# A change to a kernel

A Trainium2 kernel in Tile for eight cores. Each change is traced through the code before it is run; then its result is given, and at the end why.

## The inputs

From the reference program:

~~~python
D_MODEL = 1024
BATCH = 1
SEQ = 1024
DEPTH = 1
CHUNK = 64
SGU_CHUNK = 128
SGU_WIDTH = D_MODEL // 2
SGU_GROUPS = 4
SGU_GROUP_DIM = SGU_WIDTH // SGU_GROUPS
MLSTM_WIDTH = D_MODEL // 2
MLSTM_HEADS = 4
MLSTM_V_DIM = MLSTM_WIDTH // MLSTM_HEADS
MLSTM_QK_DIM = MLSTM_V_DIM // 2
QK_TOTAL = MLSTM_HEADS * MLSTM_QK_DIM
CONV_WIDTH = 4
MIX_WIDTH = SGU_WIDTH + MLSTM_WIDTH
IN_WIDTH = 2 * SGU_WIDTH + 2 * QK_TOTAL + 2 * MLSTM_WIDTH + 2 * MLSTM_HEADS
D_FF = ((8 * D_MODEL // 3 + 127) // 128) * 128
EPS = 1e-6
kernel_name = "hybrid_sgu_mlstm_macaron_block"
_drawn_inputs = setup_float32
def setup_float32(seed: int = 0) -> dict:
    key = jax.random.key(0)
    ks = jax.random.split(key, 24)
    def nrm(k, shape, scale):
        return jax.random.normal(k, shape, jnp.float32) * scale
    return {
        "x": nrm(ks[0], (BATCH, SEQ, D_MODEL), 1.0),
        "ffn1_norm": 1.0 + nrm(ks[1], (DEPTH, D_MODEL), 0.02),
        "ffn1_w_gate": nrm(ks[2], (DEPTH, D_MODEL, D_FF), D_MODEL ** -0.5),
        "ffn1_w_up": nrm(ks[3], (DEPTH, D_MODEL, D_FF), D_MODEL ** -0.5),
        "ffn1_w_down": nrm(ks[4], (DEPTH, D_FF, D_MODEL), D_FF ** -0.5),
        "mix_norm": 1.0 + nrm(ks[5], (DEPTH, D_MODEL), 0.02),
        "w_in": nrm(ks[6], (DEPTH, D_MODEL, IN_WIDTH), D_MODEL ** -0.5),
        "sgu_ln_g": 1.0 + nrm(ks[7], (DEPTH, SGU_WIDTH), 0.02),
        "sgu_ln_b": nrm(ks[8], (DEPTH, SGU_WIDTH), 0.02),
        "sgu_w": nrm(ks[9], (DEPTH, SGU_GROUPS, SGU_CHUNK, SGU_CHUNK), SGU_CHUNK ** -0.5),
        "sgu_b": 1.0 + nrm(ks[10], (DEPTH, SGU_GROUPS, SGU_CHUNK), 0.1),
        "conv_w": nrm(ks[11], (DEPTH, CONV_WIDTH, 2 * QK_TOTAL), CONV_WIDTH ** -0.5),
        "conv_b": nrm(ks[12], (DEPTH, 2 * QK_TOTAL), 0.02),
        "igate_b": nrm(ks[13], (DEPTH, MLSTM_HEADS), 0.1),
        "fgate_b": jnp.linspace(3.0, 6.0, MLSTM_HEADS, dtype=jnp.float32)[None, :]
                    + nrm(ks[14], (DEPTH, MLSTM_HEADS), 0.1),
        "mh_norm": 1.0 + nrm(ks[15], (DEPTH, MLSTM_WIDTH), 0.02),
        "w_out": nrm(ks[16], (DEPTH, MIX_WIDTH, D_MODEL), MIX_WIDTH ** -0.5),
        "ffn2_norm": 1.0 + nrm(ks[17], (DEPTH, D_MODEL), 0.02),
        "ffn2_w_gate": nrm(ks[18], (DEPTH, D_MODEL, D_FF), D_MODEL ** -0.5),
        "ffn2_w_up": nrm(ks[19], (DEPTH, D_MODEL, D_FF), D_MODEL ** -0.5),
        "ffn2_w_down": nrm(ks[20], (DEPTH, D_FF, D_MODEL), D_FF ** -0.5),
        "final_norm": 1.0 + nrm(ks[21], (D_MODEL,), 0.02),
    }
def setup_float32(seed=0):
    import zlib
    import numpy as np
    out = dict(_drawn_inputs(seed))
    spreads = {}
    factors = {'ffn1_norm': 5.295,
     'mix_norm': 3.153,
     'sgu_ln_g': 89.904,
     'sgu_ln_b': 94.918,
     'conv_b': 37.14,
     'igate_b': 200.0,
     'mh_norm': 200.0,
     'ffn2_norm': 36.043,
     'final_norm': 20.845,
     'sgu_b': 14.236}
    for name, (base, spread) in spreads.items():
        noise = np.random.default_rng([zlib.crc32(name.encode()), seed]).standard_normal(out[name].shape)
        drawn = base * np.exp(spread * noise) if base else spread * noise
        out[name] = __import__('jax').numpy.asarray(drawn.astype(out[name].dtype))
    for name, factor in factors.items():
        out[name] = (out[name] * factor).astype(out[name].dtype)
    return out
def setup_inputs():
    return {k: jnp.asarray(v).astype(jnp.bfloat16) for k, v in setup_float32(0).items()}
~~~

## The kernel

This version passes the check below. Parts that the changes do not touch are left out, as marked.

~~~python
import numpy as np
import ml_dtypes
from concourse import mybir, bass
from concourse.libnrt import (
    get_dma_mask_from_physical,
    PhysicalAddress,
    logical_to_physical_core_id,
)
BF = mybir.dt.bfloat16
F32 = mybir.dt.float32
ALU = mybir.AluOpType
ACTF = mybir.ActivationFunctionType
AX = mybir.AxisListType
POOL = mybir.EngineType.Pool
EPS = 1e-6
NT = 11
# ... lines 17 to 24 left out
def _peer(arm, r):
    lg = arm.logical - arm.logical % 8 + r
    ph = logical_to_physical_core_id(lg, arm.node_id_4)
    pa = PhysicalAddress.from_phys(ph, node_id=arm.node_id_4)
    return pa, get_dma_mask_from_physical(arm.pa.phys, ph)
def kernel(tc, ins, outs):
    nc = tc.nc
    out = outs[0]
    def after(inst, other, why):
        tc.add_manual_dep(
            inst.ins,
            other.ins.name,
# ... lines 37 to 63 left out
    cb_d = nc.inline_tensor(cb_np, name="cbd")
# ... lines 65 to 70 left out
    ) as psum:
        def T(shape, dt, name, tag=None, bufs=1):
            if tag:
                return pool.tile(shape, dt, name=name, tag=tag, bufs=bufs)
            return pool.tile(shape, dt, name=name)
        cnt = [0]
        def PS(dt=F32):
            cnt[0] += 1
            n = "p%d" % cnt[0]
            if dt == F32:
                return psum.tile([128, 512], F32, name=n, tag="ps")
            return psum.tile([128, 1024], BF, name=n, tag="ps")
# ... lines 83 to 85 left out
        cb = T([128, 384], BF, "cb")
        ident, negm, ones = cb[:, 0:128], cb[:, 128:256], cb[:, 256:384]
        idf = T([4, 4], F32, "idf")
        tab = T([128, 32], F32, "tab")
        e4 = T([4, 132], F32, "e4")
        nsel = T([4, 768], BF, "nsel")
        half = T([128, 8], F32, "half")
        wg_ = T([128, 8, 1408], BF, "wg_")
        wu_ = T([128, 8, 1408], BF, "wu_")
        wd_ = T([128, NT, 1024], BF, "wd_")
        win = T([128, 8, 2568], BF, "win")
        hff = T([128, NT, 256], BF, "hff")
        recvP = T([128, 1024], BF, "recvP")
        halo = T([128, 8, 12], BF, "halo")
# ... lines 100 to 111 stand in the diff
            d = nc.sync.dma_start(out=o, in_=i)
            if len(wdma) >= 2:
                after(d, wdma[-2], "pace")
            if gate is not None:
                after(d, gate, "gate")
            wdma.append(d)
            return d
        def bc(dst, src):
            nc.sync.dma_start(out=dst, in_=src.partition_broadcast(128))
        def gload(name, src):
            g = T([128, 1024], BF, name, "gbt", 2)
            bc(g[:], src)
            return g
        def strided(dst, src):
            nc.sync.dma_start(
                out=dst, in_=src.rearrange("(c p) -> p c", p=128),
# ... lines 128 to 141 stand in the diff
            lambda: nc.sync.dma_start(
                out=tab[:], in_=tab_d[bass.ds(pid, 1), :, :].rearrange("o p c -> (o p) c")),
            lambda: nc.sync.dma_start(out=sgw[:], in_=ins["sgu_w"][0].rearrange("g t s -> t g s")),
            lambda: nc.sync.dma_start(out=idf[:], in_=idf_d[:, :]),
            lambda: nc.sync.dma_start(out=e4[:], in_=e4_d[:, :]),
            lambda: nc.sync.dma_start(out=nsel[:], in_=nsel_d[:, :]),
            lambda: nc.sync.dma_start(out=igb[:, 0:1], in_=ins["igate_b"][0].rearrange("(h o) -> h o", o=1)),
            lambda: nc.sync.dma_start(out=igb[:, 1:2], in_=ins["fgate_b"][0].rearrange("(h o) -> h o", o=1)),
            lambda: strided(cw[:, :, 0], ins["conv_w"][0, 0]),
            lambda: strided(cw[:, :, 1], ins["conv_w"][0, 1]),
            lambda: strided(cw[:, :, 2], ins["conv_w"][0, 2]),
            lambda: strided(cw[:, :, 3], ins["conv_w"][0, 3]),
            lambda: strided(cw[:, :, 4], ins["conv_b"][0]),
            lambda: strided(lng[:], ins["sgu_ln_g"][0]),
            lambda: bc(lnb[:], ins["sgu_ln_b"][0]),
            lambda: bc(bsb[:], ins["sgu_b"][0].rearrange("g t -> (g t)")),
            lambda: bc(mhn[:], ins["mh_norm"][0]),
        ]
        def ffn_w(f, gates=None, extra=()):
            gates = gates or {}
            extra = list(extra)
            G, U, Dn = (ins[f + s][0] for s in ("_w_gate", "_w_up", "_w_down"))
            j0 = 0
            for ci, w in enumerate((2, 3, 3, 3)):
                c = slice(j0 * 128, (j0 + w) * 128)
                for dst, src in ((wg_, G), (wu_, U)):
                    wload(
# ... lines 169 to 172 left out
                    if ci > 0:
                        for _ in range(2):
# ... lines 175 to 177 left out
            k0 = 0
            for ci, w in enumerate((4, 4, 3)):
                wload(
                    wd_[:, k0 : k0 + w, :],
                    Dn[k0 * 128 : (k0 + w) * 128, :].rearrange(
                        "(k p) c -> p k c", p=128
                    ),
                    gates.get(4 + ci),
                )
                for _ in range(2):
                    if extra:
                        extra.pop(0)()
                k0 += w
        ffn_w("ffn1", extra=small)
        gm = gload("gm", ins["mix_norm"][0])
        WI = ins["w_in"][0]
        def win_load(c0, c1, gate=None):
# ... lines 195 to 205 stand in the diff
            v = T([128, w], F32, name + "v")
            nc.gpsimd.tensor_scalar(v[:], ss, 1.0 / n, eps, ALU.mult, ALU.add)
            r = T([128, w], F32, name + "r")
            nc.gpsimd.tensor_tensor(r[:], v[:], half[:, 0:w], ALU.pow)
            return r
        def norm_begin(name):
            return (
                T([128, 2], F32, name + "ss"),
                T([128, 1024], F32, name + "xg", "xg"),
                name,
            )
        def norm_half(st, xin, g, n):
            ss, xg, _ = st
            c = slice(n * 512, n * 512 + 512)
            nc.scalar.activation(sqj[:, c], xin[:, c], ACTF.Square, accum_out=ss[:, n : n + 1])
            nc.vector.tensor_tensor(xg[:, c], xin[:, c], g[:, c], ALU.mult)
# ... lines 222 to 236 stand in the diff
                    nc.tensor.transpose(
                        pt[:, k * 128 : k * 128 + 128],
                        xn[:, kk * 128 : kk * 128 + 128],
                        ident,
                    )
                src = pt[:, 0:512].rearrange("p (k t) -> p k t", k=4)
                if q == 0:
                    nc.scalar.copy(dst[:, 0:4, :], src)
                else:
                    nc.vector.tensor_copy(dst[:, 4:8, :], src)
        NS = 4
        def ffn_mm(p, j, o, t0, t1):
            c = slice(j * 128, j * 128 + 128)
            for w, oo in ((wg_, 0), (wu_, 256)):
# ... lines 251 to 260 left out
        def ffn_act(name, p, j):
            sg = pool.tile([128, 256], F32, name=name + "sg%d" % j, tag="sg", bufs=2)
            nc.scalar.activation(sg[:], p[:, 0:256], ACTF.Silu)
            nc.vector.tensor_tensor(hff[:, j, :], sg[:], p[:, 256:512], ALU.mult)
        def ffn_up(name):
            ps = []
            for j in range(NS):
                p = PS()
# ... lines 269 to 273 left out
            for j in range(NS, NT):
                p = PS()
                ffn_mm(p, j, 0, 0, 2)
                ffn_act(name, p, j)
        def ffn_down(b, n):
            p = PS()
            for k in range(NT):
                nc.tensor.matmul(
                    p[:],
                    hff[:, k, b * 128 : b * 128 + 128],
                    wd_[:, k, n * 512 : n * 512 + 512],
                    start=(k == 0),
                    stop=(k == NT - 1),
# ... lines 287 to 293 stand in the diff
                    cc.remote_dma(
                        dst, src, remote_sem=sem, pid=arm.pa.pnc ^ 1,
                        routing_id=arm.pa.rid, dma_engine_mask=0xFFFF,
                    )
                return cc.wait_inc(sem, 16, acquire=[dst])
            def ffn(name, resid, sems, dst, nst, g, xr):
                ffn_up(name)
                sp = T([128, 1024], BF, name + "sp", "xpp")
                for n in range(2):
                    c = slice(n * 512, n * 512 + 512)
                    p = ffn_down(1, n)
                    nc.vector.tensor_copy(sp[:, n * 512 : n * 512 + 256], p[:, 0:256])
                    nc.scalar.copy(sp[:, n * 512 + 256 : n * 512 + 512], p[:, 256:512])
# ... lines 307 to 316 stand in the diff
                    norm_half(nst, dst, g, n)
                return w
            sta = norm_begin("n1a")
            for n in range(2):
                norm_half(sta, xo, g1, n)
            norm_T(sta, xT[:, 0, :, :])
            stb = norm_begin("n1b")
            for n in range(2):
                norm_half(stb, xpp, g1, n)
            norm_T(stb, xT[:, 1, :, :])
            diag = T([128, 4, 5, 128], BF, "diag")
            for c in range(4):
                nc.gpsimd.tensor_tensor(
                    diag[:, c, :, :],
                    ident.unsqueeze(1).to_broadcast([128, 5, 128]),
                    cw[:, c, :].unsqueeze(2).to_broadcast([128, 5, 128]),
                    ALU.mult,
                )
            gb = T([4, 2], F32, "gb")
            nc.gpsimd.tensor_copy(gb[:, 0:1], igb[:, 0:1])
            nc.gpsimd.tensor_scalar(gb[:, 1:2], igb[:, 1:2], -1.0, None, ALU.mult)
            lngf = T([128, 4], F32, "lngf")
            nc.gpsimd.tensor_copy(lngf[:], lng[:])
            mhh = T([128, 512], BF, "mhh")
# ... lines 341 to 346 stand in the diff
            st2 = norm_begin("n2")
# ... lines 348 to 356 stand in the diff
            for gi in (1, 0):
                c = 2560 + 4 * gi
                for k in range(8):
                    nc.tensor.matmul(
                        pg[0:4, gi * 128 : gi * 128 + 128], win[:, k, c : c + 4],
                        hT[:, k, :], start=(k == 0), stop=(k == 7),
                    )
            qkr = T([128, 4, 132], BF, "qkr")
            pr = PS()
            for c in (2, 3, 0, 1):
                for k in range(8):
                    nc.tensor.matmul(
                        pr[:, c * 128 : c * 128 + 128],
                        win[:, k, 1024 + c * 128 : 1152 + c * 128],
                        hT[:, k, :], start=(k == 0), stop=(k == 7),
                    )
# ... lines 373 to 378 stand in the diff
                halo[:], hs[:].rearrange("p k t -> p (k t)"),
                remote_sem=s[2], repeat="R p c -> S p R c",
# ... lines 381 to 408 stand in the diff
                start=True, stop=True,
            )
            for j in range(3):
                nc.tensor.transpose(pst[:, 8 + 4 * j : 12 + 4 * j], rows[:, j, :], idf[:])
            sv = T([128, 20], F32, "sv")
            nc.vector.tensor_copy(sv[:], pst[:, 0:20])
            acol, bcol, mcol = sv[:, 8:12], sv[:, 12:16], sv[:, 16:20]
            inc = cc.remote_dma_broadcast_einops(
# ... lines 417 to 443 stand in the diff
                    nc.tensor.matmul(
                        pc[:, c * 128 : c * 128 + 128], diag[:, ch, 4, :], ones,
                        start=True, stop=False,
                    )
                    for j in (3, 2, 1, 0):
                        nc.tensor.matmul(
# ... lines 450 to 499 stand in the diff
            nc.vector.tensor_reduce(mz[:], t3[:], AX.X, ALU.max)
# ... lines 501 to 532 stand in the diff
                nc.tensor.matmul(pe_[:, c], nsel[:, c], Mt[:], start=True, stop=False)
                nc.tensor.matmul(pe_[:, c], ident, negm, start=False, stop=True)
            ps2 = PS()
            for p_ in range(2):
                c = slice(p_ * 128, p_ * 128 + 128)
# ... lines 538 to 544 stand in the diff
            S2 = T([128, 256], BF, "S2")
# ... lines 546 to 710 stand in the diff
            gf = gload("gf", ins["final_norm"][:])
            x3f = T([128, 1024], F32, "x3f", "x1")
            stf = norm_begin("nf")
            ffn("f2", x2, s[6:8], x3f, stf, gf, x2)
            rf = norm_rstd(stf)
# ... lines 716 to 722 stand in the diff
                cc.remote_dma(
                    allx[:, me, :], y[:], remote_sem=s[8 if me < 4 else 9], pid=pa.pnc,
                    routing_id=pa.rid, dma_engine_mask=mask,
                )
                if me == 0:
                    cc.wait_inc(s[8], 64, acquire=[allx[:, 0:4, :]])
                    cc.wait_inc(s[9], 32, acquire=[allx[:, 4:8, :]])
        for h in range(2):
            nc.sync.dma_start(
                out=out[0, h * 512 : h * 512 + 512].rearrange("(r p) f -> p r f", r=4),
                in_=allx[:, h * 4 : h * 4 + 4], cond=(pid == 0), cond_hint=True,
            )
~~~

## The check

Each version is built for the chip and then run in the instruction-level simulator with its race detector on. The run must end, and the outputs must be finite and agree with the reference within bounds. A version can fail by a data race, a semaphore race, a deadlock, NaN or inf, wrong values, a read of memory that it has not written, or a refusal by the build. The simulator fills memory that was never written with NaN and refuses most reads of bytes that still belong to an earlier tile. Tile gives a tile its slot at its first write; tiles of one tag take their slots in the order in which the code first writes them, while other ready work may be reordered; a deadlock over slots is found when the kernel is built.

## Change 1, to the kernel above

~~~diff
--- before.py
+++ after.py
@@ -100,12 +100,14 @@
         stg = T([128, 8, 8], F32, "stg")
         cst = T([128, 8, 258], BF, "cst")
         allx = T([128, 8, 1024], BF, "allx")
-        nc.scalar.preload_act_table(ACTF.Silu)
+        wz = T([128, 512], BF, "wz")
+        nc.vector.memset(wz[:], 0.0)
         nc.vector.memset(half[:], -0.5)
         nc.gpsimd.memset(allx[:, 0:3, :], 0.0)
         nc.vector.memset(allx[:, 3:8, :], 0.0)
+        nc.sync.dma_start(out=cb[:], in_=cb_d[:, :])
+        apid = nc.scalar.partition_id()
         pid = nc.sync.partition_id()
-        apid = nc.scalar.partition_id()
         hb = apid % 2
         wdma = []
         def wload(o, i, gate=None):
@@ -128,14 +130,14 @@
                 allow_slow_non_contiguous=True,
             )
         nc.scalar.dma_start(out=xo[:], in_=ins["x"][0, bass.ds(hb * 128, 128), :])
+        g1 = gload("g1", ins["ffn1_norm"][0])
         nc.scalar.dma_start(out=xpp[:], in_=ins["x"][0, bass.ds(128 - hb * 128, 128), :])
-        g1 = gload("g1", ins["ffn1_norm"][0])
-        nc.sync.dma_start(out=cb[:], in_=cb_d[:, :])
-        sgw = T([128, 4, 128], BF, "sgw", "tsgw")
+        nc.scalar.preload_act_table(ACTF.Silu)
+        sgw = T([128, 4, 128], BF, "sgw", "tW")
         cw = T([128, 4, 5], BF, "cw")
         lng = T([128, 4], BF, "lng")
-        lnb = T([128, 512], BF, "lnb", "tlnb")
-        bsb = T([128, 512], BF, "bsb", "tbsb")
+        lnb = T([128, 512], BF, "lnb", "tE")
+        bsb = T([128, 512], BF, "bsb", "tyb")
         mhn = T([128, 512], BF, "mhn", "tmhn")
         igb = T([4, 2], BF, "igb")
         small = [
@@ -195,11 +197,19 @@
             return wload(
                 win[:, :, c0:c1], WI[:, c0:c1].rearrange("(k p) c -> p k c", p=128), gate
             )
-        win_load(2048, 2568)
-        win_load(1024, 1536)
-        win_load(1536, 2048)
-        win_load(512, 1024)
-        win_load(0, 512)
+        win_load(2560, 2568)
+        for c0 in (1280, 1024, 1536, 1792, 512, 768, 0, 256, 2048, 2304):
+            win_load(c0, c0 + 256)
+        def wo(k, n):
+            return (wg_ if n == 0 else wu_)[:, k, 640:1152]
+        def wo_load(k0, n, gate=None):
+            wload(
+                (wg_ if n == 0 else wu_)[:, k0 : k0 + 4, 640:1152],
+                ins["w_out"][0, k0 * 128 : (k0 + 4) * 128, n * 512 : n * 512 + 512].rearrange(
+                    "(k p) c -> p k c", p=128
+                ),
+                gate,
+            )
         sqj = T([128, 1024], BF, "sqj")
         def rstd_of(ss, n, name, eps=EPS):
             w = ss.shape[-1]
@@ -222,15 +232,21 @@
         def norm_rstd(st):
             ss, xg, name = st
             v = T([128, 1], F32, name + "u")
-            nc.gpsimd.tensor_tensor(v[:], ss[:, 0:1], ss[:, 1:2], ALU.add)
-            return rstd_of(v[:], 1024.0, name)
+            nc.gpsimd.tensor_scalar(v[:], ss[:, 0:1], ss[:, 1:2], 1024.0 * EPS, ALU.add, ALU.add)
+            r = T([128, 1], F32, name + "r")
+            nc.gpsimd.tensor_tensor(r[:], v[:], half[:, 0:1], ALU.pow)
+            return r
+        def warm(n):
+            p = PS()
+            for _ in range(n):
+                nc.tensor.matmul(p[:], wz[:, 0:128], wz[:], start=True, stop=True)
         def norm_T(st, dst):
             ss, xg, name = st
             r = norm_rstd(st)
             xn = T([128, 1024], BF, name + "xn", "xn")
             for q in range(2):
                 s = slice(q * 512, q * 512 + 512)
-                nc.vector.tensor_scalar(xn[:, s], xg[:, s], r[:, 0:1], None, ALU.mult)
+                nc.vector.tensor_scalar(xn[:, s], xg[:, s], r[:, 0:1], 32.0, ALU.mult, ALU.mult)
                 pt = PS(BF)
                 for k in range(4):
                     kk = q * 4 + k
@@ -287,7 +303,7 @@
                 )
             return p
         shared = [recvP[:], halo[:], stg[:], cst[:], allx[:], xT[:, 1, :, :]]
-        with tc.collective(replica_groups=[list(range(8))], shared_outs=shared, sems=10) as cc:
+        with tc.manual_schedule(engines={mybir.EngineType.PE, mybir.EngineType.Activation, mybir.EngineType.DVE, POOL}), tc.collective(replica_groups=[list(range(8))], shared_outs=shared, sems=10) as cc:
             s = cc.sems
             def pair_send(dst, src, sem):
                 for arm in tc.SwitchCoreId([POOL], n=128):
@@ -307,10 +323,10 @@
                     w = pair_send(recvP[:, c], sp[:, c], sems[n])
                 for n in range(2):
                     c = slice(n * 512, n * 512 + 512)
+                    p = ffn_down(0, n)
                     nc.vector.scalar_tensor_tensor(
                         xr[:, c], recvP[:, c], 0.5, resid[:, c], ALU.mult, ALU.add
                     )
-                    p = ffn_down(0, n)
                     nc.vector.scalar_tensor_tensor(
                         dst[:, c], p[:], 0.5, xr[:, c], ALU.mult, ALU.add
                     )
@@ -341,6 +357,9 @@
             nc.gpsimd.tensor_scalar(mhh[:], mhn[:], 0.5, None, ALU.mult)
             v1 = T([128, 4, 129], BF, "v1")
             nc.gpsimd.memset(v1[:, :, 128:129], 1.0)
+            hred = T([128, 4, 3], F32, "hred")
+            wT = T([128, 4, 128], BF, "wT")
+            Q = T([128, 512], F32, "Q")
             rsf = T([128, 4, 8], F32, "rsf")
             nc.gpsimd.tensor_copy(rsf[:], tab[:, 24:32].unsqueeze(1).to_broadcast([128, 4, 8]))
             x1 = T([128, 1024], F32, "x1", "x1")
@@ -348,9 +367,21 @@
             xr1 = T([128, 1024], F32, "xr1", "xr")
             ffn("f1", xo, s[0:2], x1, st2, gm, xr1)
             nc.scalar.preload_act_table(ACTF.Softplus)
+            wo_load(0, 0)
+            wo_load(4, 0)
             g2 = gload("g2", ins["ffn2_norm"][0])
-            WO = ins["w_out"][0]
-            wo = wd_
+            pw = PS(BF)
+            for g in range(4):
+                nc.tensor.transpose(pw[:, g * 128 : g * 128 + 128], sgw[:, g, :], ident)
+            nc.scalar.copy(wT[:], pw[:, 0:512].rearrange("p (g t) -> p g t", g=4))
+            nc.gpsimd.memset(wT[64:128, :, 0:64], 0.0)
+            pq = PS()
+            for g in range(4):
+                nc.tensor.matmul(
+                    pq[:, g * 128 : g * 128 + 128], lnb[:, g * 128 : g * 128 + 128],
+                    wT[:, g, :], start=True, stop=True,
+                )
+            warm(10)
             hT = T([128, 8, 128], BF, "hT")
             norm_T(st2, hT)
             pg = PS()
@@ -373,6 +404,17 @@
             prv = pr[:].rearrange("p (c t) -> p c t", c=4)
             fl = T([4, 128], F32, "fl")
             nc.scalar.activation(fl[:], pg[0:4, 128:256], ACTF.Softplus, scale=-1.0, bias=gb[:, 1:2])
+            rows = T([4, 3, 128], F32, "rows")
+            nc.vector.tensor_tensor_scan(rows[:, 1, :], e4[:, 4:132], fl[:], 0.0, ALU.mult, ALU.subtract)
+            nc.vector.scalar_tensor_tensor(
+                rows[:, 0, :], pg[0:4, 0:128], gb[:, 0:1], rows[:, 1, :], ALU.add, ALU.subtract
+            )
+            Mb = T([4, 128], BF, "Mb")
+            nc.vector.tensor_tensor_scan(Mb[:], rows[:, 0, :], rows[:, 0, :], -3.0e38, ALU.max, ALU.max)
+            st = T([4, 2, 4], F32, "st")
+            nc.vector.tensor_scalar(st[:, 1, :], e4[:, 0:4], rows[:, 1, 127:128], None, ALU.mult)
+            nc.vector.tensor_scalar(st[:, 0, :], e4[:, 0:4], Mb[:, 127:128], None, ALU.mult)
+            nc.vector.tensor_copy(rows[:, 2, :], Mb[:])
             hs = T([128, 4, 3], BF, "hs")
             nc.scalar.copy(hs[:], prv[:, :, 125:128])
             inc = cc.remote_dma_broadcast_einops(
@@ -381,28 +423,7 @@
             )
             cc.wait_inc(s[2], inc, acquire=[halo[:]])
             nc.scalar.copy(qkr[:, 2:4, 4:132], prv[:, 2:4, :])
-            nc.scalar.copy(qkr[:, 0:2, 4:132], prv[:, 0:2, :])
-            rows = T([4, 3, 128], F32, "rows")
-            nc.vector.tensor_tensor_scan(rows[:, 1, :], e4[:, 4:132], fl[:], 0.0, ALU.mult, ALU.subtract)
-            nc.vector.scalar_tensor_tensor(
-                rows[:, 0, :], pg[0:4, 0:128], gb[:, 0:1], rows[:, 1, :], ALU.add, ALU.subtract
-            )
-            Mb = T([4, 128], BF, "Mb")
-            nc.vector.tensor_tensor_scan(Mb[:], rows[:, 0, :], rows[:, 0, :], -3.0e38, ALU.max, ALU.max)
-            st = T([4, 2, 4], F32, "st")
-            nc.vector.tensor_scalar(st[:, 1, :], e4[:, 0:4], rows[:, 1, 127:128], None, ALU.mult)
-            nc.vector.tensor_copy(rows[:, 2, :], Mb[:])
-            nc.vector.tensor_scalar(st[:, 0, :], e4[:, 0:4], rows[:, 2, 127:128], None, ALU.mult)
-            def tokmm(c0):
-                p = PS()
-                for k in range(8):
-                    nc.tensor.matmul(
-                        p[:], hT[:, k, :], win[:, k, c0 : c0 + 512],
-                        start=(k == 0), stop=(k == 7),
-                    )
-                return p
-            pvm = tokmm(1536)
-            nc.vector.tensor_copy(v1[:, :, 0:128], pvm[:].rearrange("p (h v) -> p h v", h=4))
+            nc.vector.tensor_copy(qkr[:, 0:2, 4:132], prv[:, 0:2, :])
             pst = PS()
             nc.tensor.matmul(
                 pst[:, 0:8], e4[:, 4:132], st[:].rearrange("p j h -> p (j h)"),
@@ -417,27 +438,35 @@
                 stg[:], sv[:, 0:8], remote_sem=s[3], repeat="R p c -> S p R c",
             )
             w_stat = cc.wait_inc(s[3], inc, acquire=[stg[:]])
-            for k0 in (0, 2, 4, 6):
-                wload(
-                    wo[:, k0 : k0 + 2, :],
-                    WO[k0 * 128 : (k0 + 2) * 128, :].rearrange("(k p) c -> p k c", p=128),
-                    w_stat,
-                )
+            wo_load(0, 1, w_stat)
+            wo_load(4, 1, w_stat)
             wgt = T([128, 4], F32, "wgt")
             nc.vector.tensor_tensor(wgt[:], acol, sv[:, 0:4], ALU.subtract)
             wge = T([128, 4], F32, "wge")
             nc.scalar.activation(wge[:], wgt[:], ACTF.Exp)
-            pv = tokmm(512)
+            def tokmm(c0):
+                p = PS()
+                for k in range(8):
+                    nc.tensor.matmul(
+                        p[:], hT[:, k, :], win[:, k, c0 : c0 + 512],
+                        start=(k == 0), stop=(k == 7),
+                    )
+                return p
+            nc.vector.tensor_tensor(Q[:], pq[:], bsb[:], ALU.add)
+            pvm = tokmm(1536)
+            nc.vector.tensor_copy(v1[:, :, 0:128], pvm[:].rearrange("p (h v) -> p h v", h=4))
             hsel = T([128, 12, 8], F32, "hsel")
             nc.vector.tensor_tensor(
                 hsel[:], halo[:].rearrange("p r c -> p c r"),
                 tab[:, 0:8].unsqueeze(1).to_broadcast([128, 12, 8]), ALU.mult,
             )
-            hred = T([128, 12], F32, "hred")
-            nc.vector.tensor_reduce(hred[:], hsel[:], AX.X, ALU.add)
-            nc.vector.tensor_copy(qkr[:, :, 1:4], hred[:].rearrange("p (k t) -> p k t", k=4))
+            nc.vector.tensor_reduce(
+                hred[:], hsel[:].rearrange("p (k t) r -> p k t r", k=4), AX.X, ALU.add
+            )
+            nc.vector.tensor_copy(qkr[:, :, 1:4], hred[:])
             q2 = T([128, 4, 128], BF, "q2")
-            for hf in (1, 0):
+            pcs_ = {}
+            def conv(hf):
                 pc = PS()
                 for c in range(2):
                     ch = hf * 2 + c
@@ -450,50 +479,67 @@
                             pc[:, c * 128 : c * 128 + 128], diag[:, ch, j, :],
                             qkr[:, ch, 1 + j : 129 + j], start=False, stop=(j == 0),
                         )
+                pcs_[hf] = pc
+            def conv_act(hf):
+                pc = pcs_[hf]
                 th = T([128, 256], F32, "th%d" % hf)
                 nc.scalar.activation(th[:], pc[:, 0:256], ACTF.Tanh, scale=0.5)
                 nc.vector.scalar_tensor_tensor(
                     q2[:, hf * 2 : hf * 2 + 2, :].rearrange("p c t -> p (c t)"),
                     th[:], 1.0, pc[:, 0:256], ALU.add, ALU.mult,
                 )
-                if hf == 1:
-                    k2 = q2[:, 2:4, :]
-                    pkt = PS(BF)
-                    for c in range(2):
-                        nc.tensor.transpose(pkt[:, c * 128 : c * 128 + 128], k2[:, c, :], ident)
-                    kw = T([128, 4, 64], BF, "kw")
-                    nc.vector.scalar_tensor_tensor(
-                        kw[:], pkt[:, 0:256].rearrange("p (h d) -> p h d", h=4), 1.0 / 32,
-                        wge[:].unsqueeze(2).to_broadcast([128, 4, 64]), ALU.mult, ALU.mult,
-                    )
-                    C = T([128, 2, 129], BF, "C")
-                    for p_ in range(2):
-                        pcs = PS()
-                        nc.tensor.matmul(
-                            pcs[:, 0:258], kw[:, 2 * p_ : 2 * p_ + 2, :].rearrange("p h d -> p (h d)"),
-                            v1[:, 2 * p_ : 2 * p_ + 2, :].rearrange("p h v -> p (h v)"),
-                            start=True, stop=True,
-                        )
-                        nc.vector.tensor_copy(C[0:64, p_, :], pcs[0:64, 0:129])
-                        nc.scalar.copy(C[64:128, p_, :], pcs[64:128, 129:258])
-                    inc = cc.remote_dma_broadcast_einops(
-                        cst[:], C[:].rearrange("p a v -> p (a v)"), remote_sem=s[4],
-                        repeat="R p c -> S p R c",
-                    )
-                    w_state = cc.wait_inc(s[4], inc, acquire=[cst[:]])
+            pu = PS()
+            def u_mm(c):
+                for k in range(8):
+                    nc.tensor.matmul(
+                        pu[:, c * 128 : c * 128 + 128], win[:, k, c * 128 : c * 128 + 128],
+                        hT[:, k, :], start=(k == 0), stop=(k == 7),
+                    )
+            conv(1)
+            conv(0)
+            u_mm(0)
+            conv_act(1)
+            k2 = q2[:, 2:4, :]
+            pkt = PS(BF)
+            for c in range(2):
+                nc.tensor.transpose(pkt[:, c * 128 : c * 128 + 128], k2[:, c, :], ident)
+            kw = T([128, 4, 64], BF, "kw")
+            nc.vector.scalar_tensor_tensor(
+                kw[:], pkt[:, 0:256].rearrange("p (h d) -> p h d", h=4), 1.0 / 32,
+                wge[:].unsqueeze(2).to_broadcast([128, 4, 64]), ALU.mult, ALU.mult,
+            )
+            u_mm(1)
+            C = T([128, 2, 129], BF, "C")
+            pcs = [PS(), PS()]
+            for p_ in range(2):
+                nc.tensor.matmul(
+                    pcs[p_][:, 0:258], kw[:, 2 * p_ : 2 * p_ + 2, :].rearrange("p h d -> p (h d)"),
+                    v1[:, 2 * p_ : 2 * p_ + 2, :].rearrange("p h v -> p (h v)"),
+                    start=True, stop=True,
+                )
+            nc.vector.tensor_copy(C[0:64, 0, :], pcs[0][0:64, 0:129])
+            nc.scalar.copy(C[0:64, 1, :], pcs[1][0:64, 0:129])
+            nc.vector.tensor_copy(C[64:128, 0, :], pcs[0][64:128, 129:258])
+            nc.scalar.copy(C[64:128, 1, :], pcs[1][64:128, 129:258])
+            inc = cc.remote_dma_broadcast_einops(
+                cst[:], C[:].rearrange("p a v -> p (a v)"), remote_sem=s[4],
+                repeat="R p c -> S p R c",
+            )
+            w_state = cc.wait_inc(s[4], inc, acquire=[cst[:]])
+            conv_act(0)
             lt, ng = tab[:, 8:16], tab[:, 16:24]
             def bh(a):
                 return a.unsqueeze(1).to_broadcast([128, 4, 8])
             stv = stg[:].rearrange("p r (j h) -> p j h r", j=2)
             blm = T([128, 4, 8], F32, "blm")
             nc.vector.tensor_tensor(blm[:], stv[:, 1], bh(lt), ALU.mult)
+            t3 = T([128, 4, 8], F32, "t3")
+            nc.vector.tensor_tensor(t3[:], stv[:, 0], bh(ng), ALU.add)
             pin = T([128, 4, 8], F32, "pin")
             nc.vector.tensor_tensor_scan(
                 pin[:].rearrange("p h r -> p (h r)"), rsf[:].rearrange("p h r -> p (h r)"),
                 blm[:].rearrange("p h r -> p (h r)"), 0.0, ALU.mult, ALU.add,
             )
-            t3 = T([128, 4, 8], F32, "t3")
-            nc.vector.tensor_tensor(t3[:], stv[:, 0], bh(ng), ALU.add)
             nc.vector.tensor_tensor(t3[:], t3[:], blm[:], ALU.add)
             nc.vector.tensor_tensor(t3[:], t3[:], pin[:], ALU.subtract)
             mz = T([128, 4], F32, "mz")
@@ -501,32 +547,36 @@
             nc.vector.tensor_scalar(mz[:], mz[:], 0.0, None, ALU.max)
             mp = T([128, 4], F32, "mp")
             nc.vector.tensor_tensor(mp[:], pin[:, :, 7], mz[:], ALU.add)
-            mpb = T([128, 4], BF, "mpb")
-            nc.vector.tensor_copy(mpb[:], mp[:])
-            mpd = T([4, 4], F32, "mpd")
-            mpc = T([4, 1], F32, "mpc")
-            nc.vector.tensor_tensor(mpd[:], mpb[0:4, :], e4[:, 0:4], ALU.mult)
-            nc.vector.tensor_reduce(mpc[:], mpd[:], AX.X, ALU.add)
-            Mt = T([4, 128], BF, "Mt")
-            nc.vector.tensor_scalar(Mt[:], Mb[:], mpc[:, 0:1], None, ALU.max)
-            mt = T([128, 4], F32, "mt")
-            nc.vector.tensor_tensor(mt[:], mcol, mpb[:], ALU.max)
-            fle = T([128, 4], F32, "fle")
-            nc.vector.scalar_tensor_tensor(fle[:], bcol, -1.0, mt[:], ALU.mult, ALU.subtract)
-            fl_ = T([128, 4], F32, "fl_")
             t3r = T([128, 2, 8], F32, "t3r")
             mpr = T([128, 2], F32, "mpr")
             for hh in range(2):
                 ph = slice(64 * hh, 64 * hh + 64)
                 t3v = t3[ph].rearrange("p (a b) r -> p a b r", b=2)[:, :, hh, :]
                 mzv = mz[ph].rearrange("p (a b) -> p a b", b=2)[:, :, hh]
-                mpv = mp[ph].rearrange("p (a b) -> p a b", b=2)[:, :, hh]
                 nc.vector.tensor_tensor(
                     t3r[ph], t3v, mzv.unsqueeze(2).to_broadcast([64, 2, 8]), ALU.subtract
                 )
+            mpb = T([128, 4], BF, "mpb")
+            nc.vector.tensor_copy(mpb[:], mp[:])
+            for hh in range(2):
+                ph = slice(64 * hh, 64 * hh + 64)
+                mpv = mp[ph].rearrange("p (a b) -> p a b", b=2)[:, :, hh]
                 nc.vector.tensor_copy(mpr[ph], mpv)
-            alr = T([128, 2, 8], BF, "alr")
+            mpd = T([4, 4], F32, "mpd")
+            mpc = T([4, 1], F32, "mpc")
+            nc.vector.tensor_tensor(mpd[:], mpb[0:4, :], e4[:, 0:4], ALU.mult)
+            mt = T([128, 4], F32, "mt")
+            nc.vector.tensor_tensor(mt[:], mcol, mpb[:], ALU.max)
+            nc.vector.tensor_reduce(mpc[:], mpd[:], AX.X, ALU.add)
+            fle = T([128, 4], F32, "fle")
+            nc.vector.scalar_tensor_tensor(fle[:], bcol, -1.0, mt[:], ALU.mult, ALU.subtract)
+            Mt = T([4, 128], BF, "Mt")
+            nc.vector.tensor_scalar(Mt[:], Mb[:], mpc[:, 0:1], None, ALU.max)
+            alr = T([128, 2, 8], F32, "alr")
             nc.scalar.activation(alr[:], t3r[:], ACTF.Exp)
+            fl_ = T([128, 4], F32, "fl_")
+            nc.scalar.activation(fl_[:], fle[:], ACTF.Exp)
+            pv = tokmm(512)
             pe_ = PS()
             for h in range(4):
                 c = slice(h * 128, h * 128 + 128)
@@ -538,7 +588,19 @@
                 nc.tensor.matmul(
                     ps2[:, c], nsel[:, 512 + p_ * 128 : 640 + p_ * 128], Mt[:], start=True, stop=True
                 )
-            E = T([128, 512], BF, "E", "tlnb")
+            pss = [PS(), PS()]
+            for hh in range(2):
+                lo = 64 * hh
+                for p_ in range(2):
+                    nc.tensor.matmul(
+                        pss[hh][:, p_ * 128 : p_ * 128 + 128], k2[lo : lo + 64, p_, :],
+                        q2[lo : lo + 64, p_, :], start=True, stop=True,
+                    )
+            dg = T([128, 2, 7, 128], BF, "dg")
+            for p_ in range(2):
+                for r in range(7):
+                    nc.vector.tensor_scalar(dg[:, p_, r, :], ident, alr[:, p_, r : r + 1], None, ALU.mult)
+            E = T([128, 512], BF, "E", "tE")
             for h in range(4):
                 c = slice(h * 128, h * 128 + 128)
                 nc.scalar.activation(E[:, c], pe_[:, c], ACTF.Exp, bias=acol[:, h : h + 1])
@@ -546,165 +608,138 @@
             for p_ in range(2):
                 c = slice(p_ * 128, p_ * 128 + 128)
                 nc.scalar.activation(S2[:, c], ps2[:, c], ACTF.Exp, bias=mpr[:, p_ : p_ + 1])
-            nc.scalar.activation(fl_[:], fle[:], ACTF.Exp)
+            W = T([128, 512], BF, "W", "tW")
+            E_ = E[:].rearrange("p (a b t) -> p a b t", a=2, b=2)
+            W_ = W[:].rearrange("p (a b t) -> p a b t", a=2, b=2)
+            for hh in range(2):
+                nc.vector.scalar_tensor_tensor(
+                    W_[:, :, hh, :], pss[hh][:, 0:256].rearrange("p (a t) -> p a t", a=2),
+                    1.0 / 32, E_[:, :, hh, :], ALU.mult, ALU.mult,
+                )
             q2s = T([128, 2, 128], BF, "q2s")
             nc.vector.tensor_tensor(
                 q2s[:].rearrange("p a t -> p (a t)"),
                 q2[:, 0:2, :].rearrange("p a t -> p (a t)"), S2[:], ALU.mult,
             )
-            dg = T([128, 2, 7, 128], BF, "dg")
-            for p_ in range(2):
-                nc.vector.tensor_tensor(
-                    dg[:, p_], ident.unsqueeze(1).to_broadcast([128, 7, 128]),
-                    alr[:, p_, 0:7].unsqueeze(2).to_broadcast([128, 7, 128]), ALU.mult,
-                )
-            W = T([128, 512], BF, "W", "tbsb")
-            E_ = E[:].rearrange("p (a b t) -> p a b t", a=2, b=2)
-            W_ = W[:].rearrange("p (a b t) -> p a b t", a=2, b=2)
-            for hh in range(2):
-                pss = PS()
-                lo = 64 * hh
-                for p_ in range(2):
-                    nc.tensor.matmul(
-                        pss[:, p_ * 128 : p_ * 128 + 128], k2[lo : lo + 64, p_, :],
-                        q2[lo : lo + 64, p_, :], start=True, stop=True,
-                    )
-                nc.vector.scalar_tensor_tensor(
-                    W_[:, :, hh, :], pss[:, 0:256].rearrange("p (a t) -> p a t", a=2),
-                    1.0 / 32, E_[:, :, hh, :], ALU.mult, ALU.mult,
-                )
-            pu = PS()
-            for c in range(4):
-                for k in range(8):
-                    nc.tensor.matmul(
-                        pu[:, c * 128 : c * 128 + 128], win[:, k, c * 128 : c * 128 + 128],
-                        hT[:, k, :], start=(k == 0), stop=(k == 7),
-                    )
-            po_ = tokmm(2048)
-            pw = PS(BF)
-            for g in range(4):
-                nc.tensor.transpose(pw[:, g * 128 : g * 128 + 128], sgw[:, g, :], ident)
-            wT = T([128, 4, 128], BF, "wT")
-            nc.scalar.copy(wT[:], pw[:, 0:512].rearrange("p (g t) -> p g t", g=4))
-            nc.vector.memset(wT[64:128, :, 0:64], 0.0)
-            pq = PS()
-            for g in range(4):
-                nc.tensor.matmul(
-                    pq[:, g * 128 : g * 128 + 128], lnb[:, g * 128 : g * 128 + 128],
-                    wT[:, g, :], start=True, stop=True,
-                )
-            Q = T([128, 512], F32, "Q")
-            nc.vector.tensor_tensor(Q[:], pq[:], bsb[:], ALU.add)
+            u_mm(2)
+            u_mm(3)
             gv = T([128, 512], F32, "gv", "gv")
             nc.scalar.activation(gv[:], pv[:], ACTF.Gelu_apprx_tanh)
-            uT = T([128, 512], BF, "uT")
-            nc.scalar.activation(uT[:], pu[:], ACTF.Gelu_apprx_tanh)
-            to = T([128, 512], F32, "to")
-            nc.scalar.activation(to[:], po_[:], ACTF.Tanh, scale=0.5)
-            Gt = to
-            nc.gpsimd.tensor_scalar(Gt[:], to[:], 1.0, None, ALU.add)
-            nc.gpsimd.tensor_tensor(Gt[:], Gt[:], mhh[:], ALU.mult)
             bst = T([128, 6], F32, "bst")
             nc.vector.bn_stats(bst[:], gv[:])
             mv = T([128, 2], F32, "mv")
             nc.vector.bn_aggr(mv[:], bst[:])
             lr = rstd_of(mv[:, 1:2], 1.0, "ln")
+            pcmb = PS()
+            for p_ in range(2):
+                for r in range(7):
+                    nc.tensor.matmul(
+                        pcmb[:, p_ * 129 : p_ * 129 + 129], dg[:, p_, r, :],
+                        cst[:, r, p_ * 129 : p_ * 129 + 129], start=(r == 0), stop=(r == 6),
+                    )
+            Cs = T([128, 2, 129], BF, "Cs")
+            nc.vector.tensor_copy(Cs[:], pcmb[:, 0:258].rearrange("p (a v) -> p a v", a=2))
+            po_ = tokmm(2048)
+            to = T([128, 512], F32, "to", "to2")
+            nc.scalar.activation(to[:], po_[:], ACTF.Tanh, scale=0.5)
+            uT = T([128, 512], BF, "uT")
+            nc.scalar.activation(uT[:], pu[:], ACTF.Gelu_apprx_tanh)
+            pn = [PS(), PS()]
+            def pnh(h):
+                return pn[h % 2][:, (h // 2) * 129 : (h // 2) * 129 + 129]
+            for hh in range(2):
+                lo = 64 * hh
+                for p_ in range(2):
+                    h = 2 * p_ + hh
+                    nc.tensor.matmul(
+                        pnh(h), W[:, h * 128 : h * 128 + 128], v1[:, h, :], start=True, stop=False
+                    )
+                    nc.tensor.matmul(
+                        pnh(h), q2s[lo : lo + 64, p_, :], Cs[lo : lo + 64, p_, :],
+                        start=False, stop=True,
+                    )
+            Gt = T([128, 512], F32, "Gt", "gt")
+            nc.vector.scalar_tensor_tensor(Gt[:], to[:], 1.0, mhh[:], ALU.add, ALU.mult)
             vn = T([128, 512], BF, "vn", "tmhn")
             nc.vector.tensor_scalar(vn[:], gv[:], mv[:, 0:1], lr[:, 0:1], ALU.subtract, ALU.mult)
             pP = PS()
             for g in range(4):
                 c = slice(g * 128, g * 128 + 128)
                 nc.tensor.matmul(pP[:, c], vn[:, c], wT[:, g, :], start=True, stop=True)
-            yT = T([128, 8, 128], BF, "yT")
-            mx = T([128, 512], F32, "mx", "gv")
-            for g in range(4):
-                c = slice(g * 128, g * 128 + 128)
-                nc.vector.scalar_tensor_tensor(
-                    mx[:, c], pP[:, c], lngf[:, g : g + 1], Q[:, c], ALU.mult, ALU.add
-                )
-            nc.vector.tensor_tensor(
-                yT[:, 0:4, :].rearrange("p g t -> p (g t)"), mx[:], uT[:], ALU.mult
-            )
-            pn = [PS(), PS()]
-            def pnh(h):
-                return pn[h % 2][:, (h // 2) * 129 : (h // 2) * 129 + 129]
-            pcmb = PS()
-            for p_ in range(2):
-                for r in range(7):
-                    nc.tensor.matmul(
-                        pcmb[:, p_ * 129 : p_ * 129 + 129], dg[:, p_, r, :],
-                        cst[:, r, p_ * 129 : p_ * 129 + 129], start=(r == 0), stop=(r == 6),
-                    )
-            Cs = T([128, 2, 129], BF, "Cs")
-            nc.vector.tensor_copy(Cs[:], pcmb[:, 0:258].rearrange("p (a v) -> p a v", a=2))
-            for hh in range(2):
-                lo = 64 * hh
-                for p_ in range(2):
-                    h = 2 * p_ + hh
-                    nc.tensor.matmul(
-                        pnh(h), W[:, h * 128 : h * 128 + 128], v1[:, h, :], start=True, stop=False
-                    )
-                    nc.tensor.matmul(
-                        pnh(h), q2s[lo : lo + 64, p_, :], Cs[lo : lo + 64, p_, :],
-                        start=False, stop=True,
-                    )
             ssn = T([128, 2, 2], F32, "ssn")
             dn = T([128, 2, 2], F32, "dn")
             dnn = T([128, 2, 2], F32, "dnn")
             for hh in range(2):
-                dv = pn[hh][:, 0:258].rearrange("p (a v) -> p a v", a=2)[:, :, 128]
-                nc.vector.tensor_scalar(dn[:, hh, :], dv, -1.0, None, ALU.mult)
-                nc.vector.tensor_tensor(dnn[:, hh, :], dv, dn[:, hh, :], ALU.max)
                 for p_ in range(2):
                     nc.scalar.activation(
                         sqj[:, 0:128], pnh(2 * p_ + hh)[:, 0:128], ACTF.Square,
                         accum_out=ssn[:, hh, p_ : p_ + 1],
                     )
+            nc.scalar.preload_act_table(ACTF.Silu)
+            for hh in range(2):
+                dv = pn[hh][:, 0:258].rearrange("p (a v) -> p a v", a=2)[:, :, 128]
+                nc.vector.tensor_scalar(dn[:, hh, :], dv, -1.0, None, ALU.mult)
+                nc.vector.tensor_tensor(dnn[:, hh, :], dv, dn[:, hh, :], ALU.max)
             flv = fl_[:].rearrange("p (a b) -> p b a", b=2)
             nc.vector.tensor_tensor(dnn[:], dnn[:], flv, ALU.max)
             D2 = T([128, 4], F32, "D2")
             dnf = dnn[:].rearrange("p a b -> p (a b)")
             nc.vector.scalar_tensor_tensor(D2[:], dnf, EPS, dnf, ALU.mult, ALU.mult)
+            nG = T([128, 4, 128], F32, "nG", "to2")
+            for hh in range(2):
+                nc.vector.tensor_tensor(
+                    nG[:].rearrange("p (a b) v -> p a b v", b=2)[:, :, hh, :],
+                    pn[hh][:, 0:258].rearrange("p (a v) -> p a v", a=2)[:, :, 0:128],
+                    Gt[:].rearrange("p (a b v) -> p a b v", a=2, b=2)[:, :, hh, :], ALU.mult,
+                )
             nc.vector.scalar_tensor_tensor(
                 D2[:], ssn[:].rearrange("p a b -> p (a b)"), 1.0 / 128, D2[:], ALU.mult, ALU.add
             )
             rs_ = T([128, 4], F32, "rs_")
             nc.gpsimd.tensor_tensor(rs_[:], D2[:], half[:, 0:4], ALU.pow)
-            yb = T([128, 512], BF, "yb", "tsgw")
+            yT = T([128, 8, 128], BF, "yT")
+            mx = T([128, 512], F32, "mx", "gv")
+            for g in range(2):
+                c = slice(g * 128, g * 128 + 128)
+                nc.vector.scalar_tensor_tensor(
+                    mx[:, c], pP[:, c], lngf[:, g : g + 1], Q[:, c], ALU.mult, ALU.add
+                )
+            yb = T([128, 512], BF, "yb", "tyb")
+            for h in range(4):
+                c = slice(h * 128, h * 128 + 128)
+                rsc = rs_[:, (h % 2) * 2 + h // 2 : (h % 2) * 2 + h // 2 + 1]
+                if h < 2:
+                    nc.vector.tensor_scalar(yb[:, c], nG[:, h, :], rsc, None, ALU.mult)
+                else:
+                    nc.scalar.mul(yb[:, c], nG[:, h, :], rsc)
+            for g in range(2, 4):
+                c = slice(g * 128, g * 128 + 128)
+                nc.vector.scalar_tensor_tensor(
+                    mx[:, c], pP[:, c], lngf[:, g : g + 1], Q[:, c], ALU.mult, ALU.add
+                )
+            nc.vector.tensor_tensor(
+                yT[:, 0:4, :].rearrange("p g t -> p (g t)"), mx[:], uT[:], ALU.mult
+            )
+            warm(4)
             pyt = PS(BF)
-            for p_ in range(2):
-                for hh in range(2):
-                    h = 2 * p_ + hh
-                    c = slice(h * 128, h * 128 + 128)
-                    nc.vector.scalar_tensor_tensor(
-                        yb[:, c], pnh(h)[:, 0:128], rs_[:, hh * 2 + p_ : hh * 2 + p_ + 1],
-                        Gt[:, c], ALU.mult, ALU.mult,
-                    )
-                    nc.tensor.transpose(pyt[:, c], yb[:, c], ident)
-            nc.scalar.copy(
-                yT[:, 4:6, :].rearrange("p g t -> p (g t)"), pyt[:, 0:256]
-            )
-            nc.vector.tensor_copy(
-                yT[:, 6:8, :].rearrange("p g t -> p (g t)"), pyt[:, 256:512]
-            )
-            nc.scalar.preload_act_table(ACTF.Silu)
+            for h in range(4):
+                c = slice(h * 128, h * 128 + 128)
+                nc.tensor.transpose(pyt[:, c], yb[:, c], ident)
+            nc.scalar.copy(yT[:, 4:6, :].rearrange("p g t -> p (g t)"), pyt[:, 0:256])
+            nc.vector.tensor_copy(yT[:, 6:8, :].rearrange("p g t -> p (g t)"), pyt[:, 256:512])
             x2 = T([128, 1024], F32, "x2", "xr")
             st3 = norm_begin("n3")
             pw_o = [PS(), PS()]
             for n in range(2):
-                for k in range(4):
-                    nc.tensor.matmul(
-                        pw_o[n][:], yT[:, k, :], wo[:, k, n * 512 : n * 512 + 512],
-                        start=(k == 0), stop=False,
+                for k in range(8):
+                    nc.tensor.matmul(
+                        pw_o[n][:], yT[:, k, :], wo(k, n), start=(k == 0), stop=(k == 7)
                     )
             for n in range(2):
                 c = slice(n * 512, n * 512 + 512)
-                for k in range(4, 8):
-                    nc.tensor.matmul(
-                        pw_o[n][:], yT[:, k, :], wo[:, k, c], start=False, stop=(k == 7)
-                    )
                 nc.vector.tensor_tensor(x2[:, c], pw_o[n][:], x1[:, c], ALU.add)
                 norm_half(st3, x2, g2, n)
+            warm(8)
             norm_T(st3, xT[:, 0, :, :])
             w_x = pair_send(xT[:, 1, :, :], xT[:, 0, :, :], s[5])
             ffn_w("ffn2", {0: w_state, 1: w_state, 2: w_x, 3: w_x, 4: w_x, 5: w_x, 6: w_x})
@@ -716,7 +751,7 @@
             y = T([128, 1024], BF, "y", "xn")
             for n in range(2):
                 c = slice(n * 512, n * 512 + 512)
-                nc.vector.tensor_scalar(y[:, c], stf[1][:, c], rf[:, 0:1], None, ALU.mult)
+                nc.vector.tensor_scalar(y[:, c], stf[1][:, c], rf[:, 0:1], 32.0, ALU.mult, ALU.mult)
             for arm in tc.SwitchCoreId([POOL], n=512):
                 me = arm.logical % 8
                 pa, mask = _peer(arm, 0)
~~~

### Trace

1. The diff in order, without judgement.
 - Preamble: new `wz` [128,512] BF memset; `cb` load, `apid`, `g1` and the Silu preload move.
 - Tags: `sgw` moves to "tW", `lnb` to "tE", `bsb` to "tyb".
 - `win` arrives in an 8-column piece and ten of 256; `wo` moves from `wd_` to columns 640:1152 of `wg_`/`wu_`.
 - `norm_rstd` folds eps and the mean, with 32.0 in `norm_T` and `y`; new `warm`.
 - `tc.manual_schedule` over PE, Activation, DVE and Pool; `ffn_down(0, n)` precedes the `recvP` read.
 - `pw`/`wT`/`pq` move before `norm_T(st2, ...)`; `rows`, `Mb`, `st` move before the halo send.
 - `hred` becomes 4x3; conv splits into `conv`/`conv_act`; `u_mm` spreads out; the C copies are reordered.
 - `alr` becomes F32 and feeds 14 `tensor_scalar`; `pss`, `pcmb`, `po_`, `pn` are reordered; `Gt`, `nG`, `yb` are rewritten, with tags "to2", "gt", "tyb".
 - The w_out matmuls become one loop of 8.

2. Norm arithmetic. Old: (sum/1024 + eps)^-0.5. New: (s0 + s1 + 1024·eps)^-0.5 times 32. Since sqrt(1024) = 32, these are equal. Every consumer of the result (`norm_T` for n1a, n1b, n2, n3 and the final `y`) has the 32.0. `rstd_of` remains for "ln", with width 1.0 and no factor. Equal values.

3. Does `win` stay fully written? The starts 0, 256, 512, 768, 1024, 1280, 1536, 1792, 2048, 2304 cover 0:2560, and 2560:2568 covers the gates. `pg` reads `c = 2560 + 4 * gi`, that is 2560:2568. Complete.

4. Does `wo` collide with gate weights? `wg_` chunks have widths 2, 3, 3, 3: columns 0:256, 256:640, 640:1024, 1024:1408. `wo_load(0, 0)` comes after `ffn("f1", ...)` in code, so its write follows the f1 reads of 640:1152 by Tile's WAR tracking. The halves k0 = 0 and 4, n = 0 and 1 write k 0..7 in both buffers; `wo(k, n)` reads exactly those. ffn2 chunks 0 and 1, gated on `w_state`, end at column 640. Chunks 2 and 3 overwrite `wo`, but `ffn_w("ffn2", ...)` is traced after the `pw_o` matmuls and gated on `w_x`, which follows x2. No overlap is unordered.

5. Can slots deadlock under code order? The "ps" count is among left-out lines; PSUM has 8 banks. Taken serially: `pq` lives to Q with `pg`, `pr`, `pst`, and dies before `pvm`. Then `pu`, `pc0`, `pkt`, `pcs` x2 make 5. Then `pu`, `pv`, `pe_`, `ps2`, `pss` x2 make 6. E, S2 and W free four of them before `pcmb`; gv frees `pv`; uT frees `pu` before `pn`. Then `pn` x2, `pP`, a warm tile, `pyt` follow, and `pw_o` comes after `pyt` is copied. Each release needs only instructions written earlier than the next first write, so code order is itself a working schedule.

6. SBUF tags. "tW": sgw is last read by the `pw` transposes, and W comes later. "tE": lnb is last read by `pq`, and E later. "tyb": bsb is last read by Q, and yb later. "to2": `to` is last read by Gt, and nG is written afterwards. "gv": gv is read by `bn_stats` and vn before mx. None of these needs a later reader of the old tile.

7. Space. Growth is 1024 bytes for wz, 2048 for "gt" and a little for alr, less five removed `v` tiles. The printed tiles with 32-byte padding, taking `xo`, `xpp` and `xT` as 2048, 2048 and 4096, come near 213,000 bytes against 208 KiB = 212,992, which the Trainium skill's SBUF page gives only as approximately usable. Lines 83 to 85, where those three presumably stand, and the pool lines are left out, so no total can be formed; this stays a risk, not a finding.

8. PSUM groups. `u_mm` opens and closes each c group before the next, so a later `start` clears bits of finished groups only. In `pn`, h=0 closes before h=2 opens in the same bank. The row halves lo=0 and lo=64 of `pss` write two different tiles, hence two banks. `pcs` copies give DVE bank 0 and Activation bank 1; where two engines do read one bank (`prv`, `pn`) Tile serializes them. `warm` writes zeros to a tile nobody reads.

9. New operands. `Mb[:, 127:128]` is a BF pointer scalar beside F32 data; the Trainium skill's page on DVE scalar operands says the engine reads a [P,1] scalar at its own dtype, and here no second pointer scalar exists. Its value equals the old `rows[:, 2, 127:128]`, a copy of Mb. `nG` has one PSUM input. The Pool memset of `wT` touches SBUF only. `nc.scalar.mul` with a [128,1] operand is ScalarE's per-partition scale.

10. Values. yb was pn·rs·Gt and is now (pn·Gt)·rs; the index `(h % 2) * 2 + h // 2` gives 0, 2, 1, 3 for h = 0..3, matching `hh * 2 + p_`. In C, rows 0:64 come from 0:129 and rows 64:128 from 129:258, as before. `dg` holds alr on the diagonal rounded to BF either way. `hred` groups (k t) in the order hs was sent. `Gt` = (to+1)·mhh, the same product.

11. Cross-core waits. The waits on s[2], s[3], s[4] keep their order after their sends on every core, and each send's inputs precede it in code. `w = pair_send(...)` for n=0 waits before the n=1 send on both peers alike, so neither waits for a later step. `recvP` is rewritten by the peer only after the peer's own `w_x` wait, which needs this core's x2 and so its f1 reads. `hT`, `halo`, `stg` and `cst` are each received once.

12. Forecast. No fault follows from the printed lines. The riskiest new access is `wo` inside `wg_`/`wu_`, closed by chunk 1 ending at column 640 and by `ffn_w("ffn2", ...)` coming after the `pw_o` loop. SBUF space, and then the BF pointer scalar, remain the likeliest refusals. The version is expected to pass.

Verdict before the run: it passes the check (chance of passing: 66 in 100).

### Result

The version was refused by the build.

~~~text
ValueError: Not enough space for pool "sb" with 208.1875 kb per partition, max_allocated=0 in MemoryType.SB. There was 207.8740234375 kb per partition left
Pool allocated at kernel.py:82
~~~

## Trying a fix

The message says that pool "sb" needs 208.1875 kb per partition while 207.8740234375 kb was left: 321 bytes too many. Step 7 left this open as a risk. The printed growth is 1024 bytes for `wz`, 2048 for `Gt` in its new tag "gt" (the old `Gt = to` took none) and 32 for the F32 `alr`; five removed 32-byte `v` tiles give back 160. That is 2944 bytes net, so the old pool needed 205.3125 kb. `Gt` and `wz` set the fault off. A repair must free at least 321 bytes. `th1` and `th0` hold 1024 bytes each, yet `th1` is last read by the `q2` product in `conv_act(1)`, before `conv_act(0)` writes `th0`. One shared tag suffices and keeps `wz` and the separate `Gt`.

~~~diff
--- before.py
+++ after.py
@@ -483,5 +483,5 @@
             def conv_act(hf):
                 pc = pcs_[hf]
-                th = T([128, 256], F32, "th%d" % hf)
+                th = T([128, 256], F32, "th%d" % hf, "th")
                 nc.scalar.activation(th[:], pc[:, 0:256], ACTF.Tanh, scale=0.5)
                 nc.vector.scalar_tensor_tensor(
~~~

One slot in place of two takes the pool to 207.1875 kb, 703 bytes under what was left. The Tanh into `th0` waits for the DVE product that reads `th1`, which stands earlier and needs only `pc` and the first Tanh, so no slot cycle arises. Values are unchanged. Later stages had not been reached: the slot order under `manual_schedule` and the BF scalar `Mb[:, 127:128]` could still hold a fault. Chance of passing: 77 in 100.

The patched version passed the check.

The pass confirms that the pool now fits and that no later fault stops the patched version, which was not run on a chip. The patch cures the fault: 1024 bytes are no longer requested. It keeps `wz` and the separate `Gt`. Letting `S2` take the slot of `kw` would free 512 bytes, untested.

## Why change 1 failed

The deciding rule is capacity. A pool whose tiles are placed without `offset=` reserves every tag at its largest tile, times its slots, whatever the schedule, and the build compares that sum with what is left. The Trainium skill's SBUF page gives approximately 208 KiB as usable. Before the change the gate product was computed in place and there was no `wz`; that pool needed 210,240 bytes, which fitted. The change asked for 213,184 with 212,863 left.

On a chip. The build refuses this version, so no program exists and nothing reaches a chip.

The trace in hindsight. Step 7 went wrong. It named the growth, put the sum "near 213,000 bytes against 208 KiB = 212,992", and then wrote "no total can be formed; this stays a risk, not a finding". It assumed that tiles whose shapes it had itself supplied left the sum open.

Their use supports the shapes: `xo` and `xpp` receive 128 rows of x, and `xT[:, 0, :, :]` receives eight 128-column blocks in two halves. Carrying the addition through, with each tag padded and counted once per slot and with `sp` in the slot of `xpp` (its own tag stands in left-out lines), gives 213,184, which is 192 above 212,992 and is the need that the build reported. Step 12 then ranked space only as a likely refusal and expected a pass, although an overflow of the pool holds on every schedule.

Step 11 also errs: it says the wait for the first half comes before the second send. `cc.wait_inc` by default holds no engine; later accesses to the acquired buffer on this core wait. Its last sentence also counts `hT` among the received buffers, but `hT` is a local tile that `norm_T(st2, hT)` writes and no send targets.

To carry over. When a change to a nearly full SBUF pool adds a tag or a slot, or enlarges the largest tile of a tag, add up every tag in padded bytes to an exact total. Treat a total above the approximately 208 KiB that the Trainium skill's SBUF page gives as a refusal, and one just under it as undecided.
